# A change to a kernel

A Trainium2 kernel in Tile for eight cores. Each change is traced through the code before it is run; then its result is given, and at the end why.

## The inputs

From the reference program:

~~~python
D_MODEL = 1024
BATCH = 1
SEQ = 256
DEPTH = 2
N_A = DEPTH // 2
N_B = DEPTH - N_A
GLA_HEADS = 4
GLA_KD = D_MODEL // 2
GLA_VD = D_MODEL
GLA_DK = GLA_KD // GLA_HEADS
GLA_DV = GLA_VD // GLA_HEADS
GLA_RANK = 16
GLA_TAU = 16.0
GLA_CHUNK = 64
FOX_HEADS = 16
FOX_HEAD_DIM = 64
FOX_WIDTH = FOX_HEADS * FOX_HEAD_DIM
FOX_BLOCK = 128
D_FF = 2816
PLE_DIM = 256
LN_EPS = 1e-5
DEEPNORM_ALPHA = (2 * DEPTH) ** 0.25
DEEPNORM_BETA = (8 * DEPTH) ** -0.25
kernel_name = "yoco_gla_fox_macaron_deepnorm"
_drawn_inputs = setup_float32
def setup_float32(seed: int = 0) -> dict:
    key = jax.random.key(0)
    ks = jax.random.split(key, 32)
    f32 = jnp.float32
    def nrm(k, shape, fan_in, scale=1.0):
        return jax.random.normal(k, shape, f32) * (scale * fan_in ** -0.5)
    def gain(k, shape):
        return 1.0 + 0.02 * jax.random.normal(k, shape, f32)
    def bias(k, shape):
        return 0.02 * jax.random.normal(k, shape, f32)
    gla_in_width = 2 * GLA_KD + 2 * GLA_VD + GLA_RANK
    return {
        "x": jax.random.normal(ks[0], (BATCH, SEQ, D_MODEL), f32),
        "p": jax.random.normal(ks[1], (DEPTH, BATCH, SEQ, PLE_DIM), f32),
        "ffn1_w_in": nrm(ks[2], (DEPTH, D_MODEL, 2 * D_FF), D_MODEL),
        "ffn1_w_out": nrm(ks[3], (DEPTH, D_FF, D_MODEL), D_FF, DEEPNORM_BETA),
        "ln1_g": gain(ks[4], (DEPTH, D_MODEL)),
        "ln1_b": bias(ks[5], (DEPTH, D_MODEL)),
        "gla_w_in": nrm(ks[6], (N_A, D_MODEL, gla_in_width), D_MODEL),
        "gla_w_a2": nrm(ks[7], (N_A, GLA_RANK, GLA_KD), GLA_RANK),
        "gla_b_a": bias(ks[8], (N_A, GLA_KD)),
        "gla_gn_g": gain(ks[9], (N_A, GLA_VD)),
        "gla_gn_b": bias(ks[10], (N_A, GLA_VD)),
        "gla_w_o": nrm(ks[11], (N_A, GLA_VD, D_MODEL), GLA_VD, DEEPNORM_BETA),
        "fox_w_kvf": nrm(ks[12], (D_MODEL, 2 * FOX_WIDTH + FOX_HEADS), D_MODEL),
        "fox_b_f": 2.0 + 2.0 * jax.random.uniform(ks[13], (FOX_HEADS,), f32),
        "fox_w_in": nrm(ks[14], (N_B, D_MODEL, 2 * FOX_WIDTH), D_MODEL),
        "fox_w_o": nrm(ks[15], (N_B, FOX_WIDTH, D_MODEL), FOX_WIDTH, DEEPNORM_BETA),
        "ln2_g": gain(ks[16], (DEPTH, D_MODEL)),
        "ln2_b": bias(ks[17], (DEPTH, D_MODEL)),
        "ffn2_w_in": nrm(ks[18], (DEPTH, D_MODEL, 2 * D_FF), D_MODEL),
        "ffn2_w_out": nrm(ks[19], (DEPTH, D_FF, D_MODEL), D_FF, DEEPNORM_BETA),
        "ple_w_gate": nrm(ks[20], (DEPTH, D_MODEL, D_MODEL), D_MODEL),
        "ple_w_proj": nrm(ks[21], (DEPTH, PLE_DIM, D_MODEL), PLE_DIM, DEEPNORM_BETA),
        "ln3_g": gain(ks[22], (DEPTH, D_MODEL)),
        "ln3_b": bias(ks[23], (DEPTH, D_MODEL)),
    }
def setup_float32(seed=0):
    import zlib
    import numpy as np
    out = dict(_drawn_inputs(seed))
    spreads = {}
    factors = {'gla_w_a2': 2.913,
     'gla_b_a': 8.0,
     'gla_gn_g': 26.735,
     'gla_gn_b': 27.406,
     'fox_b_f': 30.576}
    for name, (base, spread) in spreads.items():
        noise = np.random.default_rng([zlib.crc32(name.encode()), seed]).standard_normal(out[name].shape)
        drawn = base * np.exp(spread * noise) if base else spread * noise
        out[name] = __import__('jax').numpy.asarray(drawn.astype(out[name].dtype))
    for name, factor in factors.items():
        out[name] = (out[name] * factor).astype(out[name].dtype)
    return out
def setup_inputs():
    return {k: jnp.asarray(v).astype(jnp.bfloat16) for k, v in setup_float32(0).items()}
~~~

## The kernel

This version passes the check below. Parts that the changes do not touch are left out, as marked.

~~~python
import heapq
from concourse import mybir
import concourse.bass as bass
from concourse.masks import make_identity, make_lower_triangular, make_upper_triangular
G = [list(range(8))]
AF = mybir.ActivationFunctionType
OP = mybir.AluOpType
BF = mybir.dt.bfloat16
F32 = mybir.dt.float32
I32 = mybir.dt.int32
CORES = ("core_a", "core_b", "hbm")
ALPHA = 4.0 ** 0.25
EPS = 1e-5
NEG = -1.0e9
OFF = 5.5
SETL, SETS = "natural_log_exp_and_others", "silu_and_others"
# ... lines 17 to 27 left out
class Kernel:
    def __init__(self, tc, ins, outs):
        self.tc, self.nc, self.ins, self.out = tc, tc.nc, ins, outs[0]
    def load(self, eng, out, in_):
        ins = eng.dma_start(out=out, in_=in_)
        lst = self.loads
        if eng is self.nc.sync and self.window and len(lst) >= self.window:
# ... lines 35 to 38 left out
        if eng is self.nc.sync:
# ... lines 40 to 51 left out
    def build(self):
        tc, nc, ins = self.tc, self.nc, self.ins
        self.loads, self.window = [], 8
        with tc.sbuf_pool(name="const", bufs=1) as cp, tc.sbuf_pool(name="work", bufs=2) as wp, \
                tc.psum_pool(name="psum", bufs=1) as pp:
            self.cp, self.wp, self.pp = cp, wp, pp
            T = lambda shape, dt, name: cp.tile(shape, dt, name=name)
# ... lines 59 to 63 left out
            for key in ("10", "20", "11", "21"):
                self.ffw[key] = T([128, 8, 2, 352], BF, f"ffw{key}")
                self.ffo[key] = T([128, 3, 1024], BF, f"ffo{key}")
            self.load_ffn("ffn1", 0, self.ffw["10"], self.ffo["10"])
            nc.scalar.dma_start(out=x_sb[1][:], in_=ins["x"][0, 128:256, :])
            self.lnp = T([128, 3, 2, 2, 8], BF, "lnp")
            for i in range(3):
                for j, c in enumerate("gb"):
                    self.load(nc.sync, self.lnp[:, i, j, :, :], ins[f"ln{i+1}_{c}"].rearrange("l (p k) -> p l k", p=128))
# ... lines 73 to 95 left out
            self.wgate = T([128, 2, 1024], BF, "wgate")
            self.wproj = T([128, 2, 256], BF, "wproj")
            self.p_sb = T([128, 2, 2, 256], BF, "p_sb")
            self.load(nc.sync, self.p_sb[:].rearrange("t l h n -> t (l h) n"), ins["p"].rearrange("l o (h t) n -> t (l o h) n", t=128))
            self.load(nc.sync, self.wproj[:], ins["ple_w_proj"].rearrange("l (p k) n -> p l (k n)", p=128))
            self.load(nc.sync, self.wgate[:, 0], ins["ple_w_gate"][0].rearrange("(p k) n -> p (k n)", p=128))
            self.load_ffn("ffn2", 0, self.ffw["20"], self.ffo["20"])
            fk = ins["fox_w_kvf"].rearrange("(p k) n -> p k n", p=128)
            fi = ins["fox_w_in"][0].rearrange("(p k) n -> p k n", p=128)
            self.fk = T([128, 8, 128], BF, "fk")
            self.fv = T([128, 8, 130], BF, "fv")
            self.fq = T([128, 8, 128], BF, "fq")
            self.fg = T([128, 8, 128], BF, "fg")
            self.fwo = T([128, 1024], BF, "fwo")
            self.bfr = T([128, 2], BF, "bfr")
            self.load(nc.sync, self.fv[:, :, 128:130], fk[:, :, bass.ds(self.pS * 2 + 2048, 2)])
            self.load(nc.sync, self.fv[:, :, 0:128], fk[:, :, bass.ds(self.pS * 128 + 1024, 128)])
            self.load(nc.sync, self.fk[:], fk[:, :, bass.ds(self.pS * 128, 128)])
            self.load(nc.sync, self.bfr[:], ins["fox_b_f"][bass.ds(self.pS * 2, 2)].unsqueeze(0).to_broadcast([128, 2]))
            self.load_ffn("ffn1", 1, self.ffw["11"], self.ffo["11"])
            self.load(nc.sync, self.fq[:], fi[:, :, bass.ds(self.pS * 128, 128)])
            self.load(nc.sync, self.fg[:], fi[:, :, bass.ds(self.pS * 128 + 1024, 128)])
            self.load(nc.sync, self.fwo[:], ins["fox_w_o"][0])
            self.load(nc.sync, self.wgate[:, 1], ins["ple_w_gate"][1].rearrange("(p k) n -> p (k n)", p=128))
            self.load_ffn("ffn2", 1, self.ffw["21"], self.ffo["21"])
            E = mybir.EngineType
            ORD = {E.PE, E.Activation, E.DVE, E.Pool}
            man = tc.manual_schedule(engines=ORD)
            man.__enter__()
            self.pV = nc.vector.partition_id()
            self.pT = nc.tensor.partition_id()
            warm = T([128, 512], BF, "warm")
            nc.vector.memset(warm[:], 0.0)
            self.ident = T([128, 128], BF, "ident")
            make_identity(nc, self.ident[:])
            self.ident2 = T([128, 3, 128], BF, "ident2")
            identf = T([128, 128], F32, "identf")
            nc.vector.tensor_copy(identf[:], self.ident[:])
            hi = float(1.4140625)
            nc.vector.tensor_scalar(self.ident2[:, 0, :], identf[:], hi, None, op0=OP.mult)
            nc.vector.tensor_scalar(self.ident2[:, 1, :], identf[:], ALPHA - hi, None, op0=OP.mult)
            nc.vector.tensor_scalar(self.ident2[:, 2, :], identf[:], 0.5, None, op0=OP.mult)
            self.own = T([128, 2, 128], BF, "own")
            nc.vector.memset(self.own[:], 0.0)
            nc.vector.tensor_copy(self.own[:, bass.ds(self.pV // 4, 1), :], self.ident2[:, 2:3, :])
            self.sel = T([128, 16], BF, "sel")
            self.selw = T([128, 4, 16], F32, "selw")
            iv = identf[:].rearrange("p (j t) -> p j t", t=16)
            nc.vector.tensor_tensor(self.selw[:], iv[:, 0:4, :], iv[:, 4:8, :], op=OP.add)
            nc.vector.tensor_tensor(self.selw[:, 0:2, :], self.selw[:, 0:2, :], self.selw[:, 2:4, :], op=OP.add)
            nc.vector.tensor_tensor(self.sel[:], self.selw[:, 0, :], self.selw[:, 1, :], op=OP.add)
            self.ones = T([128, 128], BF, "ones")
            nc.vector.memset(self.ones[:], 1.0 / 1024.0)
            self.one = T([1, 128], BF, "one")
            nc.vector.memset(self.one[:], 1.0)
            self.eps = T([128, 1], F32, "eps")
            nc.vector.memset(self.eps[:], EPS)
            self.zeros = T([128, 64], BF, "zeros")
            nc.vector.memset(self.zeros[:], 0.0)
            self.tri = T([128, 256], BF, "tri")
            nc.gpsimd.memset(self.tri[:], 1.0)
            nc.gpsimd.affine_select(out=self.tri[:, 0:128], in_=self.tri[:, 0:128], compare_op=OP.is_ge, fill=0.0,
                                    base=0, pattern=[[1, 128]], channel_multiplier=-1)
            self.neg = T([128, 128], BF, "neg")
            nc.gpsimd.memset(self.neg[:], 0.0)
            nc.gpsimd.affine_select(out=self.neg[:], in_=self.neg[:], compare_op=OP.is_ge, fill=NEG,
                                    base=0, pattern=[[-1, 128]], channel_multiplier=1)
            self.rmask = T([128, 128], F32, "rmask")
            nc.gpsimd.memset(self.rmask[:], 1.0)
            nc.gpsimd.memset(self.rmask[:, 0:1], 0.0)
            nc.gpsimd.memset(self.rmask[:, 64:65], 0.0)
            self.jV = (self.pV % 2) * 128
            self.lnf = T([128, 3, 2, 2, 8], F32, "lnf")
            self.gnf = T([128, 2], F32, "gnf")
            self.bff = T([128, 2], F32, "bff")
            self.a2a = [[T([128, 1024], BF, f"a2a{s}_{h}") for h in range(2)] for s in range(6)]
            self.ag = [[T([128, 8, 128], BF, f"ag{s}_{h}") for h in range(2)] for s in range(6)]
            shared = [t[:] for s in range(6) for h in range(2) for t in (self.a2a[s][h], self.ag[s][h])]
            self.kT = T([128, 256], BF, "kT")
            self.vS = [T([128, 128], BF, f"vS{h}") for h in range(2)]
            self.nl = T([128, 2, 2, 2], BF, "nl")
            self.fl = T([128, 2, 2], F32, "fl")
            self.gstate = T([128, 256], BF, "gstate")
            self.wz = T([128, 8, 128], BF, "wz")
            self.stage = [0, 0]
            man.__exit__(None, None, None)
            with tc.collective(replica_groups=G, shared_outs=shared, sems=24) as cc:
# ... lines 183 to 205 stand in the diff
        for k in range(8):
            nc.tensor.transpose(tp[:, k, :], self.wa[:, k, :], self.ident[:])
# ... lines 208 to 225 stand in the diff
            if k4 == 0:
                nc.vector.tensor_copy(x0[:, 0:4, :], ps[:])
# ... lines 228 to 264 stand in the diff
        def up(ps, j, b, k, start, stop):
            c = slice(b * 128, b * 128 + M[b])
            nc.tensor.matmul(ps[0:M[b], j, :], w[:, k, 0, c], xs(k), start=start, stop=False)
            nc.tensor.matmul(ps[0:M[b], j + 1, :], w[:, k, 1, c], xs(k), start=False, stop=stop)
        def act(ps, j, b):
            m = M[b]
            nc.scalar.activation(sil[b][0:m], ps[0:m, j, :], AF.Silu)
            nc.vector.scalar_tensor_tensor(hT[b][0:m], sil[b][0:m], 0.5, ps[0:m, j + 1, :], op0=OP.mult, op1=OP.mult)
        if first and h == 0:
# ... lines 274 to 385 stand in the diff
        sem = cc.sems[(s * 2 + h) * 2 + 1]
        ev = self.ag[s][h]
        n = cc.remote_dma_broadcast_einops(ev[:], xn[:].rearrange("p t k -> p (t k)"), remote_sem=sem, repeat="R p f -> S p R f")
        cc.wait_inc(sem, n, acquire=[ev[:]])
# ... lines 390 to 396 stand in the diff
        nc.scalar.activation(a[:], src, AF.Abs)
# ... lines 398 to 517 stand in the diff
            lf = self.sb([128, 2, 2], F32, "lf", h)
# ... lines 519 to 540 stand in the diff
            L = Ls[e]
            nc.tensor.matmul(L[:, 0:nk], nl[:, 0, e, 0:1].to_broadcast([128, 128]), self.tri[:, 0:nk], start=True, stop=False)
            nc.tensor.matmul(L[:, 0:nk], nl[:, 0, e, 1:2].to_broadcast([128, 128]), self.tri[:, 0:nk], **kw)
            if h == 1:
# ... lines 545 to 600 stand in the diff
            dst = o[:, :, z * 4:z * 4 + 4].rearrange("t p k -> t k p")
            if z == 0:
                nc.vector.tensor_copy(dst, ps[:])
# ... lines 604 to 609 stand in the diff
~~~

## The check

Each version is built for the chip and then run in the instruction-level simulator with its race detector on. The run must end, and the outputs must be finite and agree with the reference within bounds. A version can fail by a data race, a semaphore race, a deadlock, NaN or inf, wrong values, a read of memory that it has not written, or a refusal by the build. The simulator fills memory that was never written with NaN and refuses most reads of bytes that still belong to an earlier tile. Tile gives a tile its slot at its first write; tiles of one tag take their slots in the order in which the code first writes them, while other ready work may be reordered; a deadlock over slots is found when the kernel is built.

## Change 1, to the kernel above

~~~diff
--- before.py
+++ after.py
@@ -183,23 +183,51 @@
                 self.cc = cc
                 with tc.manual_schedule(engines=ORD):
                     nc.scalar.preload_act_table_set(SETS)
-                    wps = self.ps([128, 512], F32, "warmp", "T")
-                    for i in range(4):
-                        nc.tensor.matmul(wps[:], warm[:, 0:128], warm[:], start=True, stop=True)
+                    self.warm = warm
+                    self.fill(4)
                     self.x0, self.xown, self.xs = [None, None], [None, None], [None, None]
-                    self.merge([self.half(0), self.half(1), self.prep()], [0.0, OFF + 1.9, 6.5])
-    def merge(self, gens, starts):
-        q = [(s, i) for i, s in enumerate(starts)]
-        heapq.heapify(q)
-        while q:
-            t, i = heapq.heappop(q)
+                    self.merge([self.half(0), self.half(1), self.prep(), self.pprep()])
+    def merge(self, gens):
+        self.locks, self.ltime, self.free = {}, {}, {}
+        nxt = {}
+        for i, g in enumerate(gens):
+            nxt[i] = next(g)
+        while nxt:
+            best = None
+            for i, (eng, dur, ready, acq, pri) in nxt.items():
+                if any(self.locks.get(l, i) != i for l in acq):
+                    continue
+                st = max([ready, self.free.get(eng, 0.0)] + [self.ltime.get(l, 0.0) for l in acq])
+                if best is None or (st - pri, i) < best[0]:
+                    best = ((st - pri, i), st, i)
+            assert best is not None, (self.locks, nxt)
+            _, st, i = best
+            eng, dur, ready, acq, pri = nxt[i]
+            if eng == "PE" and "T" not in self.locks and self.free.get("PE", 0.0) > 5.0:
+                gap = st - max(self.free["PE"], self.ltime.get("T", 0.0))
+                if gap > 0.8:
+                    self.fill(min(int((gap - 0.3) / 0.27), 10))
+            for l in acq:
+                self.locks[l] = i
+            self.free[eng] = st + dur
+            self.cur = i
             try:
-                dt = next(gens[i])
-                heapq.heappush(q, (t + dt, i))
+                nxt[i] = gens[i].send(st + dur)
             except StopIteration:
-                pass
+                del nxt[i]
+    def fill(self, n):
+        ps = self.ps([128, 512], F32, "warmp", "T")
+        for i in range(n):
+            self.nc.tensor.matmul(ps[:], self.warm[:, 0:128], self.warm[:], start=True, stop=True)
+    def seg(self, eng, dur, ready, *acq, pri=0.0):
+        t = yield (eng, dur, ready, acq, pri)
+        return t
+    def rel(self, lock, t):
+        assert self.locks.pop(lock) == self.cur
+        self.ltime[lock] = t
     def prep(self):
         nc = self.nc
+        t = yield from self.seg("PE", 0.6, 12.0, "T")
         nc.vector.tensor_scalar(self.lnf[:, :, 0], self.lnp[:, :, 0], 0.375, None, op0=OP.mult)
         nc.vector.tensor_copy(self.lnf[:, :, 1], self.lnp[:, :, 1])
         tp = self.ps([16, 8, 128], BF, "wtp", "T")
@@ -208,18 +236,22 @@
         waT = self.sb([16, 8, 128], BF, "waT", 0)
         nc.vector.tensor_copy(waT[:], tp[:])
         nc.vector.tensor_copy(self.gnf[:], self.gn[:])
-        yield 0.8
+        self.rel("T", t + 0.7)
+        t += 0.9
         for z in range(2):
+            t = yield from self.seg("PE", 0.25, t, "T")
             wp = self.ps([128, 4, 128], F32, "wzp", "T")
             for k in range(4):
                 nc.tensor.matmul(wp[:, k, :], waT[:, z * 4 + k, :], self.wa2[0:16, :], start=True, stop=True)
             nc.scalar.copy(self.wz[:, z * 4:z * 4 + 4, :], wp[:])
-            yield 0.8
+            self.rel("T", t + 0.7)
     def half(self, h):
         nc, T = self.nc, lambda shape, dt, name: self.cp.tile(shape, dt, name=name)
         x0 = T([128, 8, 128], BF, f"x0T{h}")
         self.x0[h] = x0
+        t = 3.0 if h == 0 else 3.5
         for k4 in range(2):
+            t = yield from self.seg("PE", 0.3, t)
             ps = self.ps([128, 4, 128], BF, "xtp", f"{'XZ'[k4]}{h}")
             for k in range(4):
                 nc.tensor.transpose(ps[:, k, :], self.x_sb[h][:, k4 * 4 + k::8], self.ident[:])
@@ -228,37 +260,36 @@
             else:
                 nc.scalar.copy(x0[:, 4:8, :], ps[:])
         self.xs[h] = lambda k: x0[:, k, :]
-        yield 0.5
+        t += 0.7
         xo = T([128, 16, 8], BF, f"xown{h}")
         nc.vector.tensor_copy(xo[:].rearrange("p t k -> p k t"), x0[:, :, bass.ds(self.pV * 16, 16)])
         self.xown[h] = xo
-        yield from self.ffn(h, "10", first=True)
+        t = yield from self.ffn(h, "10", t, first=True)
         if h == 1:
-            self.nc.scalar.preload_act_table_set(SETL)
-        yield from self.reduce_ln(h, 0, 0, 0)
-        yield from self.gla(h)
+            nc.scalar.preload_act_table_set(SETL)
+        t = yield from self.reduce_ln(h, 0, 0, 0, t)
+        t = yield from self.gla(h, t)
         if h == 1:
-            self.nc.scalar.preload_act_table_set(SETS)
-        yield from self.reduce_ln(h, 1, 1, 0)
-        yield from self.ffn(h, "20", ple=0)
-        yield from self.reduce_ln(h, 2, 2, 0)
-        yield from self.ffn(h, "11", kvf=True)
-        yield from self.reduce_ln(h, 3, 0, 1)
-        yield from self.fox(h)
+            nc.scalar.preload_act_table_set(SETS)
+        t = yield from self.reduce_ln(h, 1, 1, 0, t)
+        t = yield from self.ffn(h, "20", t, ple=0)
+        t = yield from self.reduce_ln(h, 2, 2, 0, t)
+        t = yield from self.ffn(h, "11", t, kvf=True)
+        t = yield from self.reduce_ln(h, 3, 0, 1, t)
+        t = yield from self.fox(h, t)
         if h == 1:
-            self.nc.scalar.preload_act_table_set(SETS)
-        yield from self.reduce_ln(h, 4, 1, 1)
-        yield from self.ffn(h, "21", ple=1)
-        yield from self.reduce_ln(h, 5, 2, 1)
-        yield from self.store(h)
+            nc.scalar.preload_act_table_set(SETS)
+        t = yield from self.reduce_ln(h, 4, 1, 1, t)
+        t = yield from self.ffn(h, "21", t, ple=1)
+        t = yield from self.reduce_ln(h, 5, 2, 1, t)
+        yield from self.store(h, t)
     def ps(self, shape, dt, name, tag):
         return self.pp.tile(shape, dt, name=name, tag=tag, bufs=1)
     def sb(self, shape, dt, name, h):
         return self.wp.tile(shape, dt, name=name, tag=name + f"_{h}", bufs=1)
-    def ffn(self, h, key, ple=None, first=False, kvf=False):
+    def ffn(self, h, key, t, ple=None, first=False, kvf=False):
         nc = self.nc
         w, wo, xs = self.ffw[key], self.ffo[key], self.xs[h]
-        sil, hT = [None] * 3, [None] * 3
         M = (128, 128, 96)
         sil = [self.sb([128, 128], F32, f"sil{b}", h) for b in range(3)]
         hT = [self.sb([128, 128], BF, f"hT{b}", h) for b in range(3)]
@@ -274,112 +305,122 @@
             X = self.ps([128, 4, 128], F32, "ffx", f"X{h}")
             Z = self.ps([128, 2, 128], F32, "ffz", f"Z{h}")
             for k in range(8):
+                if k % 2 == 0:
+                    t = yield from self.seg("PE", 0.85, max(t, 3.7 + 1.1 * (k // 2)), pri=1.0)
                 up(Z, 0, 1, k, k == 0, k == 7)
                 for b in ((0, 2) if k < 7 else (2, 0)):
                     up(X, b, b, k, k + b == 0, k == 7 and b == 0)
-                if k % 2:
-                    yield 1.0
             act(Z, 0, 1)
             act(X, 0, 0)
-            yield 0.6
             act(X, 2, 2)
             order = (1, 0, 2)
         else:
             for b in range(3):
-                ps = self.ps([128, 2, 128], F32, "ffx", f"{'XZX'[b]}{h}")
                 for k in range(8):
+                    if k % 4 == 0:
+                        t = yield from self.seg("PE", 0.5, max(t, 7.8 if first else 0))
+                    if k == 0:
+                        ps = self.ps([128, 2, 128], F32, "ffx", f"{'XZX'[b]}{h}")
                     up(ps, 0, b, k, k == 0, k == 7)
                 act(ps, 0, b)
-                yield 0.9
             order = (0, 1, 2)
+        tu = t
         if ple is not None:
-            pl = self.ple(h, ple)
-            yield 0.3
+            t, pl = yield from self.ple(h, ple, t)
         if kvf:
-            self.kvf_f(h)
-        Y = [self.ps([128, 512], F32, f"Y{n}", f"Y{n}") for n in range(2)]
+            t = yield from self.kvf_f(h, t)
         for i, b in enumerate(order):
+            rdy = [max(t, tu - 0.2), max(t, tu), max(t, tu + 0.75)][i]
+            t = yield from self.seg("PE", 0.5, rdy, "Y")
+            if i == 0:
+                Y = [self.ps([128, 512], F32, f"Y{n}", f"Y{n}") for n in range(2)]
             if i == 2 and ple is not None:
                 for n in range(2):
                     nc.tensor.matmul(Y[n][:, bass.ds((self.pT % 4) * 128, 128)], self.own[:, n, :], pl[:], start=False, stop=False)
             for n in range(2):
                 nc.tensor.matmul(Y[n][:], hT[b][0:M[b]], wo[0:M[b], b, n * 512:(n + 1) * 512], start=(i == 0), stop=(i == 2))
-            yield 0.45
         if kvf and h == 1:
             nc.scalar.preload_act_table_set(SETL)
-        yield from self.evac_send(h, Y)
+        t = yield from self.evac_send(h, Y, t)
         if kvf:
-            self.kvf(h)
-    def ple(self, h, l):
+            yield from self.kvf(h, t)
+        return t
+    def ple(self, h, l, t):
         nc = self.nc
         xs = self.xs[h]
-        pT = self.sb([128, 2, 128], BF, "pT", h)
-        tp = self.ps([128, 2, 128], BF, "ptp", "T")
+        t = yield from self.seg("PE", 0.7, t, "T")
+        zp = self.ps([128, 2, 128], F32, "zp", "T")
+        for k in range(8):
+            nc.tensor.matmul(zp[:, 0, :], xs(k), self.wgate[:, l, k * 128:(k + 1) * 128], start=(k == 0), stop=False)
         for kb in range(2):
-            nc.tensor.transpose(tp[:, kb, :], self.p_sb[:, l, h, kb::2], self.ident[:])
-        nc.vector.tensor_copy(pT[:], tp[:])
-        zp = self.ps([128, 2, 128], F32, "zp", "T")
-        for k in range(8):
-            nc.tensor.matmul(zp[:, 0, :], xs(k), self.wgate[:, l, k * 128:(k + 1) * 128], start=(k == 0), stop=(k == 7))
-        for kb in range(2):
-            nc.tensor.matmul(zp[:, 1, :], pT[:, kb, :], self.wproj[:, l, kb * 128:(kb + 1) * 128], start=(kb == 0), stop=(kb == 1))
+            nc.tensor.matmul(zp[:, 1, :], self.ptT[l][h][:, kb, :], self.wproj[:, l, kb * 128:(kb + 1) * 128], start=False, stop=(kb == 1))
         th = self.sb([128, 128], F32, "plth", h)
         nc.scalar.activation(th[:], zp[:, 0, :], AF.Tanh, scale=0.5)
         pl = self.sb([128, 128], BF, "pl", h)
         nc.vector.scalar_tensor_tensor(pl[:], th[:], 1.0, zp[:, 1, :], op0=OP.add, op1=OP.mult)
-        return pl
-    def evac_send(self, h, Y):
+        self.rel("T", t + 0.75)
+        return t, pl
+    def evac_send(self, h, Y, t):
         nc, cc = self.nc, self.cc
         s = self.stage[h]
         part = self.sb([128, 1024], BF, f"part", h)
+        t = yield from self.seg("DVE", 0.6, t + 0.05, pri=0.2)
         nc.vector.tensor_copy(part[:, 0:512], Y[0][:])
         nc.scalar.copy(part[:, 512:1024], Y[1][:])
         sem = cc.sems[(s * 2 + h) * 2]
         recv = self.a2a[s][h]
         n = cc.remote_dma_broadcast_einops(recv[:], part[:], remote_sem=sem, rearrange="R (S t) f -> S (R t) f")
         cc.wait_inc(sem, n, acquire=[recv[:]])
-        yield 0.6
-    def reduce_ln(self, h, s, i, l):
+        self.rel("Y", t + 0.1)
+        return t + 0.15 + 1.4
+    def reduce_ln(self, h, s, i, l, t):
         nc, cc = self.nc, self.cc
         recv = self.a2a[s][h]
+        yield from self.seg("PE", 0.15, t - 1.3, "S")
         S = self.ps([128, 160], F32, "lnS", "S")
         xo = self.xown[h][:].rearrange("p t k -> p (t k)")
         nc.tensor.matmul(S[:, 0:128], self.ident2[:, 0, :], xo, start=True, stop=False)
         nc.tensor.matmul(S[:, 0:128], self.ident2[:, 1, :], xo, start=False, stop=False)
-        yield 1.4
+        t = yield from self.seg("PE", 0.2, t, pri=0.25)
         for k in range(8):
             nc.tensor.matmul(S[:, k:128:8], recv[:, k::8], self.sel[:], start=False, stop=(k == 7))
-        yield 0.3
         rr = self.sb([128, 2, 128], BF, "rr", h)
+        t = yield from self.seg("DVE", 0.53, t + 0.15, pri=0.25)
         nc.vector.tensor_copy(rr[:, 0, :], S[:, 0:128])
         nc.vector.tensor_tensor(rr[:, 1, :], S[:, 0:128], rr[:, 0, :], op=OP.mult)
-        yield 0.5
+        t = yield from self.seg("PE", 0.25, t + 0.1, pri=0.25)
         st = S[:, 128:160].rearrange("p (a t) -> p a t", a=2)
         for k in range(8):
             nc.tensor.matmul(st, self.ones[:], rr[:, :, k::8], start=(k == 0), stop=(k == 7))
-        yield 0.4
         bc = lambda a: a.unsqueeze(2).to_broadcast([128, 16, 8])
         bk = lambda a: a.unsqueeze(1).to_broadcast([128, 16, 8])
         q = self.sb([128, 6, 16], F32, "lnq", h)
-        t0, v, y0, t, w, p = (q[:, j, :] for j in range(6))
+        t0, v, y0, w1, w, p = (q[:, j, :] for j in range(6))
         y = self.sb([128, 16], F32, "lny", h)
         d = self.sb([128, 16, 8], F32, "lnd", h)
         dg = self.sb([128, 16, 8], F32, "lndg", h)
         mu = self.sb([128, 16], F32, "lnmu", h)
-        nc.vector.tensor_copy(mu[:], st[:, 0])
-        nc.vector.tensor_tensor(t0, mu[:], mu[:], op=OP.mult)
-        nc.vector.scalar_tensor_tensor(v, st[:, 1], EPS, t0, op0=OP.add, op1=OP.subtract)
-        nc.vector.tensor_tensor(d[:], S[:, 0:128].rearrange("p (t k) -> p t k", k=8), bc(mu[:]), op=OP.subtract)
-        yield 0.5
-        nc.vector.tensor_scalar(y0.bitcast(I32), v.bitcast(I32), -0.5, 1597463007.0, op0=OP.mult, op1=OP.add)
-        nc.vector.tensor_tensor(t, y0, y0, op=OP.mult)
-        nc.vector.tensor_tensor(dg[:], d[:], bk(self.lnf[:, i, 0, l, :]), op=OP.mult)
-        nc.vector.tensor_tensor(w, t, v, op=OP.mult)
-        yield 0.6
-        nc.vector.scalar_tensor_tensor(p, w, -10.0 / 3.0, w, op0=OP.add, op1=OP.mult)
-        nc.vector.scalar_tensor_tensor(y[:], p, 5.0, y0, op0=OP.add, op1=OP.mult)
-        yield 0.4
-        nc.vector.tensor_tensor(d[:], dg[:], bc(y[:]), op=OP.mult)
+        V = nc.vector
+        ops = [
+            (0.09, lambda: V.tensor_copy(mu[:], st[:, 0])),
+            (0.21, lambda: V.tensor_tensor(t0, mu[:], mu[:], op=OP.mult)),
+            (0.21, lambda: V.scalar_tensor_tensor(v, st[:, 1], EPS, t0, op0=OP.add, op1=OP.subtract)),
+            (0.20, lambda: V.tensor_tensor(d[:], S[:, 0:128].rearrange("p (t k) -> p t k", k=8), bc(mu[:]), op=OP.subtract)),
+            (0.09, lambda: V.tensor_scalar(y0.bitcast(I32), v.bitcast(I32), -0.5, 1597463007.0, op0=OP.mult, op1=OP.add)),
+            (0.20, lambda: V.tensor_tensor(w1, y0, y0, op=OP.mult)),
+            (0.20, lambda: V.tensor_tensor(dg[:], d[:], bk(self.lnf[:, i, 0, l, :]), op=OP.mult)),
+            (0.09, lambda: V.tensor_tensor(w, w1, v, op=OP.mult)),
+            (0.21, lambda: V.scalar_tensor_tensor(p, w, -10.0 / 3.0, w, op0=OP.add, op1=OP.mult)),
+            (0.21, lambda: V.scalar_tensor_tensor(y[:], p, 5.0, y0, op0=OP.add, op1=OP.mult)),
+            (0.33, lambda: V.tensor_tensor(d[:], dg[:], bc(y[:]), op=OP.mult)),
+        ]
+        t += 0.12
+        for j, (dt, f) in enumerate(ops):
+            t = yield from self.seg("DVE", dt, t, pri=0.3)
+            f()
+            if j == 3:
+                self.rel("S", t + 0.1)
+        t = yield from self.seg("DVE", 0.33, t, pri=0.3)
         xn = self.cp.tile([128, 16, 8], BF, name=f"xn{s}_{h}")
         nc.vector.tensor_tensor(xn[:], d[:], bk(self.lnf[:, i, 1, l, :]), op=OP.add)
         self.xown[h] = xn
@@ -390,7 +431,7 @@
         evf = ev[:].rearrange("p r f -> p (r f)")
         self.xs[h] = lambda k: evf[:, k::8]
         self.stage[h] = s + 1
-        yield 0.6 + 1.4
+        return t + 1.45
     def softplus_na(self, src, shape, h, name):
         nc = self.nc
         a = self.sb(shape, F32, name + "a", h)
@@ -398,120 +439,139 @@
         nc.scalar.activation(a[:], a[:], AF.Exp, scale=-1.0)
         nc.scalar.activation(a[:], a[:], AF.Ln, bias=1.0)
         return a
-    def gla(self, h):
+    def gla(self, h, t):
         nc, xs = self.nc, self.xs[h]
-        X, Z, TT = f"X{h}", f"Z{h}", "T"
+        X, Z = f"X{h}", f"Z{h}"
+        t = yield from self.seg("PE", 0.55, t)
         zr = self.ps([128, 2, 128], F32, "zr", X)
         nc.tensor.matmul(zr[:, 0, :], self.ba[:], self.one[:], start=True, stop=False)
         for k in range(8):
             nc.tensor.matmul(zr[:, 0, :], self.wz[:, k, :], xs(k), start=False, stop=False)
+        t = yield from self.seg("PE", 0.5, t)
         for k in range(8):
             nc.tensor.matmul(zr[:, 1, :], self.gr[:, k, :], xs(k), start=False, stop=(k == 7))
-        yield 0.95
         la = self.sb([128, 2, 128], F32, "la", h)
+        tz = yield from self.seg("ACT", 1.2, t + 0.15)
         a = self.softplus_na(zr[:], [128, 2, 128], h, "gl")
+        t = yield from self.seg("PE", 0.5, t)
         qkv = self.ps([128, 4, 128], F32, "gqk", Z)
         qk, vp = qkv[:, 0:2, :], qkv[:, 2:4, :].rearrange("p a b -> p (a b)")
         for k in range(8):
             nc.tensor.matmul(qk[:, 0, :], self.gq[:, k, :], xs(k), start=(k == 0), stop=False)
+        t = yield from self.seg("PE", 0.5, t)
         for k in range(8):
             nc.tensor.matmul(qk[:, 1, :], self.gk[:, k, :], xs(k), start=False, stop=(k == 7))
-        yield 0.9
+        t = yield from self.seg("PE", 0.9, t)
         for k in range(8):
             nc.tensor.matmul(vp, xs(k), self.gv[:, k, :], start=(k == 0), stop=(k == 7))
+        tv = t
+        t = yield from self.seg("DVE", 0.35, tz + 0.1)
         nc.vector.scalar_tensor_tensor(la[:], zr[:], 0.0, a[:], op0=OP.min, op1=OP.subtract)
-        yield 0.4
+        t = yield from self.seg("DVE", 0.32, t + 0.13)
         c = self.sb([128, 128], F32, "gc", h)
         nc.vector.tensor_tensor_scan(c[:], self.rmask[:], la[:, 0, :], 0.0, op0=OP.mult, op1=OP.add)
         sg = self.sb([128, 128], F32, "gsg", h)
         nc.scalar.activation(sg[:], la[:, 1, :], AF.Exp)
-        yield 0.4
+        te = yield from self.seg("ACT", 0.42, t + 0.15)
         E = [self.sb([128, 128], F32, f"gE{j}", h) for j in range(3)]
         l16 = self.sb([128, 2], F32, "gl16", h)
         nc.vector.tensor_scalar(l16[:], c[:, 63::64], 1.0 / 16, None, op0=OP.mult)
         v = self.sb([128, 256], BF, "gv", h)
-        nc.vector.tensor_copy(v[:], vp)
         nc.scalar.activation(E[0][:], c[:], AF.Exp, scale=1.0 / 16)
         nc.scalar.activation(E[1][:], c[:], AF.Exp, scale=-1.0 / 16)
-        yield 0.45
+        yield from self.seg("DVE", 0.33, tv + 0.1)
+        nc.vector.tensor_copy(v[:], vp)
         nchunk = 2 if h == 0 else 1
         for j in range(nchunk):
             nc.scalar.activation(E[2][:, j * 64:(j + 1) * 64], c[:, j * 64:(j + 1) * 64], AF.Exp, bias=l16[:, j:j + 1], scale=-1.0 / 16)
         qd = self.sb([128, 128], BF, "gqd", h)
         ki = self.sb([128, 128], BF, "gki", h)
         ks = self.sb([128, 128], BF, "gks", h)
+        t = yield from self.seg("DVE", 0.4, te)
         nc.vector.scalar_tensor_tensor(qd[:], qk[:, 0, :], 128.0 ** -0.5, E[0][:], op0=OP.mult, op1=OP.mult)
         nc.vector.tensor_tensor(ki[:], qk[:, 1, :], E[1][:], op=OP.mult)
-        yield 0.4
         W = 64 * nchunk
+        t = yield from self.seg("DVE", 0.2, t + 0.1)
         nc.vector.tensor_tensor(ks[:, 0:W], qk[:, 1, 0:W], E[2][:, 0:W], op=OP.mult)
-        sr = self.sb([128, 2, 128], F32, "gsr", h)
-        nc.vector.tensor_tensor(sr[:, 0, :], zr[:, 1, :], sg[:], op=OP.mult)
-        at = self.ps([128, 128], F32, "gat", TT)
+        t = yield from self.seg("PE", 0.15, t + 0.1, "T", pri=0.2)
+        at = self.ps([128, 128], F32, "gat", "T")
         nc.tensor.matmul(at[64:128, 0:64], self.zeros[:], qd[:, 0:64], start=True, stop=True)
         nc.tensor.matmul(at[0:64, 0:64], ki[:, 0:64], qd[:, 0:64], start=True, stop=True)
         nc.tensor.matmul(at[64:128, 64:128], ki[:, 64:128], qd[:, 64:128], start=True, stop=True)
         nc.tensor.matmul(at[0:64, 64:128], ks[:, 0:64], qd[:, 64:128], start=True, stop=True)
-        yield 0.35
+        t = yield from self.seg("DVE", 0.2, t + 0.1, pri=0.2)
         aT = self.sb([128, 128], BF, "gaT", h)
         nc.vector.tensor_tensor(aT[:], at[:], self.tri[:, 0:128], op=OP.mult)
+        self.rel("T", t + 0.1)
         if h == 1:
             q3 = self.sb([128, 64], BF, "gq3", h)
             nc.vector.tensor_scalar(q3[:], qd[:, 64:128], E[0][:, 63:64], None, op0=OP.mult)
-        nc.vector.tensor_scalar(sr[:, 1, :], sr[:, 0, :], self.gnf[:, 1:2], None, op0=OP.mult)
-        nc.vector.tensor_scalar(sr[:, 0, :], sr[:, 0, :], self.gnf[:, 0:1], None, op0=OP.mult)
-        yield 0.3
+        sr = self.sb([128, 2, 128], F32, "gsr", h)
+        nc.vector.tensor_tensor(sr[:, 0, :], zr[:, 1, :], sg[:], op=OP.mult)
+        t = yield from self.seg("PE", 0.25, t + 0.35 + 0.15 * h, pri=0.2)
         o = self.ps([128, 256], F32, "go", X)
         nc.tensor.matmul(o[:], aT[:], v[:], start=True, stop=(h == 0))
         if h == 1:
             nc.tensor.matmul(o[0:64, :], qd[:, 0:64], self.gstate[:], start=False, stop=True)
             nc.tensor.matmul(o[64:128, :], q3[:], self.gstate[:], start=False, stop=True)
-        yield 0.35
+        t = yield from self.seg("DVE", 0.33, t + 0.12, pri=0.2)
         bs = self.sb([128, 6], F32, "gbs", h)
         nc.vector.bn_stats(bs[:], o[:])
+        t = yield from self.seg("DVE", 0.08, t + 0.12, pri=0.2)
         mv = self.sb([128, 2], F32, "gmv", h)
         nc.vector.bn_aggr(mv[:], bs[:])
-        yield 0.6
+        t = yield from self.seg("ACT", 0.45, t + 0.12, pri=0.2)
         y = self.sb([128, 1], F32, "gny", h)
         nc.scalar.activation(y[:], mv[:, 1:2], AF.Ln, bias=self.eps[:])
         nc.scalar.activation(y[:], y[:], AF.Exp, scale=-0.5)
-        yield 0.6
+        nc.vector.tensor_scalar(sr[:, 1, :], sr[:, 0, :], self.gnf[:, 1:2], None, op0=OP.mult)
+        nc.vector.tensor_scalar(sr[:, 0, :], sr[:, 0, :], self.gnf[:, 0:1], None, op0=OP.mult)
+        t = yield from self.seg("DVE", 0.33, t + 0.12, pri=0.2)
         on = self.sb([128, 128], BF, "gon", h)
         nc.vector.tensor_scalar(on[:], o[:, bass.ds(self.jV, 128)], mv[:, 0:1], y[:], op0=OP.subtract, op1=OP.mult)
-        yield 0.3
-        tp = self.ps([128, 128], BF, "gtp", TT)
+        t = yield from self.seg("PE", 0.1, t + 0.12, "T", pri=0.2)
+        tp = self.ps([128, 128], BF, "gtp", "T")
         nc.tensor.transpose(tp[:], on[:], self.ident[:])
-        yield 0.2
+        t = yield from self.seg("DVE", 0.53, t + 0.12, pri=0.2)
         t1 = self.sb([128, 128], F32, "gt1", h)
         nc.vector.tensor_tensor(t1[:], tp[:], sr[:, 0, :], op=OP.mult)
         og = self.sb([128, 128], BF, "gog", h)
         nc.vector.tensor_tensor(og[:], t1[:], sr[:, 1, :], op=OP.add)
-        yield 0.55
+        self.rel("T", t)
+        t = yield from self.seg("PE", 0.5, t + 0.1, "Y", pri=0.2)
         Y = [self.ps([128, 512], F32, f"Y{n}", f"Y{n}") for n in range(2)]
         for n in range(2):
             nc.tensor.matmul(Y[n][:], og[:], self.gwo[:, n * 512:(n + 1) * 512], start=True, stop=True)
-        yield 0.45
-        yield from self.evac_send(h, Y)
+        t = yield from self.evac_send(h, Y, t)
         if h == 0:
+            u = yield from self.seg("DVE", 0.25, t - 1.4)
             kst = self.sb([128, 128], BF, "gkst", h)
             nc.vector.tensor_scalar(kst[:, 0:64], ks[:, 0:64], E[0][:, 127:128], None, op0=OP.mult)
             nc.vector.tensor_copy(kst[:, 64:128], ks[:, 64:128])
+            u = yield from self.seg("PE", 0.1, u + 0.1)
             tk = self.ps([128, 128], BF, "gtk", Z)
             nc.tensor.transpose(tk[:], kst[:], self.ident[:])
+            u = yield from self.seg("DVE", 0.15, u + 0.1)
             kT = self.sb([128, 128], BF, "gkT", h)
             nc.vector.tensor_copy(kT[:], tk[:])
+            u = yield from self.seg("PE", 0.12, u + 0.1)
             gs = self.ps([128, 256], F32, "gs", Z)
             nc.tensor.matmul(gs[:], kT[:], v[:], start=True, stop=True)
             nc.vector.tensor_copy(self.gstate[:], gs[:])
-    def kvf_f(self, h):
+            self.have_state = True
+        return t
+    def kvf_f(self, h, t):
         nc, xs = self.nc, self.xs[h]
         if h == 0:
             nc.vector.tensor_copy(self.bff[:], self.bfr[:])
+        t = yield from self.seg("PE", 0.25, t, "T")
         fp = self.ps([128, 2], F32, "ffp", "T")
         for k in range(8):
             nc.tensor.matmul(fp[:], xs(k), self.fv[:, k, 128:130], start=(k == 0), stop=(k == 7))
         nc.vector.tensor_tensor(self.fl[:, h, :], fp[:], self.bff[:], op=OP.add)
-    def kvf(self, h):
+        self.rel("T", t + 0.3)
+        return t
+    def kvf(self, h, t):
         nc, xs = self.nc, self.xs[h]
         if h == 1:
             a = self.softplus_na(self.fl[:], [128, 2, 2], h, "fl_")
@@ -519,22 +579,28 @@
             nc.vector.scalar_tensor_tensor(lf[:], self.fl[:], 0.0, a[:], op0=OP.min, op1=OP.subtract)
             nc.vector.tensor_scalar(self.nl[:, :, :, 0], lf[:], -1.0, None, op0=OP.mult)
             nc.vector.scalar_tensor_tensor(self.nl[:, :, :, 1], lf[:], -1.0, self.nl[:, :, :, 0], op0=OP.mult, op1=OP.subtract)
+            self.have_nl = True
+        yield from self.seg("PE", 0.5, t - 2.1)
         kv = self.ps([128, 256], F32, "fkv", f"Z{h}")
         for k in range(8):
             nc.tensor.matmul(kv[:, 128:256], xs(k), self.fv[:, k, 0:128], start=(k == 0), stop=False)
+        yield from self.seg("PE", 0.5, t - 1.6)
         for k in range(8):
             nc.tensor.matmul(kv[:, 0:128], self.fk[:, k, :], xs(k), start=False, stop=(k == 7))
         nc.scalar.copy(self.vS[h][:], kv[:, 128:256])
         nc.scalar.copy(self.kT[:, h * 128:(h + 1) * 128], kv[:, 0:128])
-    def fox(self, h):
+    def fox(self, h, t):
         nc, xs = self.nc, self.xs[h]
         nk = 128 * (h + 1)
         nl = self.nl
+        t = yield from self.seg("PE", 0.5, t, "T")
         qg = self.ps([128, 2, 128], F32, "fqg", "T")
         for k in range(8):
             nc.tensor.matmul(qg[:, 0, :], self.fq[:, k, :], xs(k), start=(k == 0), stop=(k == 7))
         qT = self.sb([128, 128], BF, "fqT", h)
+        tq = yield from self.seg("DVE", 0.2, t + 0.1)
         nc.vector.tensor_scalar(qT[:], qg[:, 0, :], 0.125, None, op0=OP.mult)
+        t = yield from self.seg("PE", 0.5, t)
         Ls = [self.ps([128, 256], F32, f"fL{e}", f"{'XZ'[e]}{h}") for e in range(2)]
         kw = dict(start=False, stop=False)
         for e in range(2):
@@ -545,56 +611,77 @@
                 for z in range(2):
                     nc.tensor.matmul(L[:, 128:256], nl[:, 1, e, z:z + 1].to_broadcast([128, 128]), self.tri[:, 0:128], **kw)
             nc.tensor.matmul(L[:, nk - 128:nk], self.ident[:], self.neg[:], **kw)
+        t = yield from self.seg("PE", 0.2, max(t, tq + 0.1))
         for e in range(2):
             nc.tensor.matmul(Ls[e][:, 0:nk], qT[e * 64:(e + 1) * 64, :], self.kT[e * 64:(e + 1) * 64, 0:nk], start=False, stop=True)
-        yield 1.3
+        tl = t
+        tg = yield from self.seg("PE", 0.5, t)
         for k in range(8):
             nc.tensor.matmul(qg[:, 1, :], self.fg[:, k, :], xs(k), start=(k == 0), stop=(k == 7))
-        nm = self.sb([128, 2], F32, "fnm", h)
+        nm = [self.sb([128, 1], F32, f"fnm{e}", h) for e in range(2)]
+        t = yield from self.seg("DVE", 0.5, tl + 0.1)
         for e in range(2):
-            nc.vector.tensor_reduce(nm[:, e:e + 1], Ls[e][:, 0:nk], axis=mybir.AxisListType.X, op=OP.max, negate=True)
-        yield 0.4
+            nc.vector.tensor_reduce(nm[e][:], Ls[e][:, 0:nk], axis=mybir.AxisListType.X, op=OP.max, negate=True)
         P = [self.sb([128, 256], BF, f"fP{e}", h) for e in range(2)]
         rs = [self.sb([128, 1], F32, f"frs{e}", h) for e in range(2)]
         rc = [self.sb([128, 1], F32, f"frc{e}", h) for e in range(2)]
         Pn = [self.sb([128, 256], BF, f"fPn{e}", h) for e in range(2)]
+        t = yield from self.seg("ACT", 0.65, t)
         for e in range(2):
-            nc.scalar.activation(P[e][:, 0:nk], Ls[e][:, 0:nk], AF.Exp, bias=nm[:, e:e + 1], accum_out=rs[e][:])
-        yield 0.6
+            nc.scalar.activation(P[e][:, 0:nk], Ls[e][:, 0:nk], AF.Exp, bias=nm[e][:], accum_out=rs[e][:])
+        t = yield from self.seg("DVE", 0.5, t - 0.1)
         for e in range(2):
             nc.vector.reciprocal(rc[e][:], rs[e][:])
             nc.vector.tensor_scalar(Pn[e][:, 0:nk], P[e][:, 0:nk], rc[e][:], None, op0=OP.mult)
-        yield 0.4
+        ta = yield from self.seg("ACT", 0.75, max(tg + 0.1, t - 0.5))
+        a = self.softplus_na(qg[:, 1, :], [128, 128], h, "fg_")
         nb = nk // 128
+        t = yield from self.seg("PE", 0.12 * nb, t + 0.1)
         tp = self.ps([128, 2, nb, 128], BF, "ftp", f"X{h}")
         PT = self.sb([128, 2, nb, 128], BF, "fPT", h)
         for e in range(2):
             for b in range(nb):
                 nc.tensor.transpose(tp[:, e, b, :], Pn[e][:, b * 128:(b + 1) * 128], self.ident[:])
+        t = yield from self.seg("DVE", 0.2 + 0.15 * nb, t + 0.1)
         nc.vector.tensor_copy(PT[:], tp[:])
-        a = self.softplus_na(qg[:, 1, :], [128, 128], h, "fg_")
-        lg = self.sb([128, 128], F32, "flg", h)
-        nc.vector.scalar_tensor_tensor(lg[:], qg[:, 1, :], 0.0, a[:], op0=OP.min, op1=OP.subtract)
-        sg = self.sb([128, 128], F32, "fsg", h)
-        nc.scalar.activation(sg[:], lg[:], AF.Exp)
-        yield 0.6
+        t = yield from self.seg("PE", 0.12 * nb, t + 0.1)
         oT = self.ps([128, 128], F32, "foT", f"Z{h}")
         for e in range(2):
             for b in range(nb):
                 nc.tensor.matmul(oT[e * 64:(e + 1) * 64, :], self.vS[b][:, e * 64:(e + 1) * 64], PT[:, e, b, :], start=(b == 0), stop=(b == nb - 1))
-        yield 0.3
+        tb = yield from self.seg("DVE", 0.2, ta + 0.1)
+        lg = self.sb([128, 128], F32, "flg", h)
+        nc.vector.scalar_tensor_tensor(lg[:], qg[:, 1, :], 0.0, a[:], op0=OP.min, op1=OP.subtract)
+        sg = self.sb([128, 128], F32, "fsg", h)
+        self.rel("T", tb)
+        nc.scalar.activation(sg[:], lg[:], AF.Exp)
+        t = yield from self.seg("DVE", 0.2, max(t + 0.1, tb + 0.4))
         og = self.sb([128, 128], BF, "fog", h)
         nc.vector.tensor_tensor(og[:], sg[:], oT[:], op=OP.mult)
-        yield 0.35
+        t = yield from self.seg("PE", 0.5, t + 0.1, "Y")
         Y = [self.ps([128, 512], F32, f"Y{n}", f"Y{n}") for n in range(2)]
         for n in range(2):
             nc.tensor.matmul(Y[n][:], og[:], self.fwo[:, n * 512:(n + 1) * 512], start=True, stop=True)
-        yield 0.45
-        yield from self.evac_send(h, Y)
-    def store(self, h):
+        t = yield from self.evac_send(h, Y, t)
+        return t
+    def pprep(self):
+        nc = self.nc
+        self.ptT = [[None, None], [None, None]]
+        for l, t in ((0, 21.0), (1, 55.0)):
+            for h in range(2):
+                t = yield from self.seg("PE", 0.12, t, "T")
+                pT = self.cp.tile([128, 2, 128], BF, name=f"ptT{l}{h}")
+                self.ptT[l][h] = pT
+                tp = self.ps([128, 2, 128], BF, "ptp", "T")
+                for kb in range(2):
+                    nc.tensor.transpose(tp[:, kb, :], self.p_sb[:, l, h, kb::2], self.ident[:])
+                nc.vector.tensor_copy(pT[:], tp[:])
+                self.rel("T", t + 0.4)
+    def store(self, h, t):
         nc, xs = self.nc, self.xs[h]
         o = self.sb([128, 128, 8], BF, "part", h)
         for z in range(2):
+            t = yield from self.seg("PE", 0.25, t)
             ps = self.ps([128, 4, 128], BF, "stp", f"{'XZ'[z]}{h}")
             for k in range(4):
                 nc.tensor.transpose(ps[:, k, :], xs(z * 4 + k), self.ident[:])
@@ -604,6 +691,5 @@
             else:
                 nc.scalar.copy(dst, ps[:])
         nc.sync.dma_start(out=self.out[0, h * 128:(h + 1) * 128, :], in_=o[:].rearrange("t p k -> t (p k)"))
-        yield 1.0
 def kernel(tc, ins, outs):
     Kernel(tc, ins, outs).build()
~~~

### Trace

1. Hunks in order.
- The `warmp` matmuls move into `fill` (PSUM tag `T`). `merge` becomes a list scheduler with locks `T`, `S`, `Y`, and `pprep` joins the generators.
- `prep` gains `seg("PE", 0.6, 12.0, "T")` ahead of its writes of `lnf`, `gnf`, `wz`.
- `half` and `ffn` take explicit times, and the Y tiles are created under lock `Y`.
- `ple` reads `self.ptT` and packs `zp` into one start group.
- `evac_send` and `reduce_ln` take times; the DVE ops become a list of lambdas, each behind its own `seg`.
- `gla`, `kvf_f`, `kvf`, `fox` are re-segmented; `fnm` splits in two; `have_state` and `have_nl` are set.
- `pprep` writes `ptT`; `store` gets a `seg`.

2. How does `merge` fix program order? The code after a `yield` runs when its segment is picked. The pick minimises `(st - pri, i)`, with `st = max([ready, self.free.get(eng, 0.0)] + ...)`. Equal keys go to the lower index: half 0, half 1, prep (2), pprep (3). Inside `manual_schedule` the emission order is each listed engine's order, and a producer in one generator must be picked before a consumer in another. The diff has no data wait in `merge`.

3. Cross-generator values are `lnf`, `wz`, `gnf` (prep); `ptT` (pprep); `gstate` (half 0 to half 1); `nl` (half 1 to half 0). `have_state` and `have_nl` are only assigned in the printed lines, so they guard nothing. Each case depends on modelled time.

4. `lnf`: is its write picked before the first read? The writes stand in `prep` after its first `seg`: `nc.vector.tensor_scalar(self.lnf[:, :, 0], ...)`. The first read is op j=6 of `reduce_ln(0, 0, 0, 0)`: `dg = d * bk(self.lnf[:, i, 0, l, :])`. The loop is run by hand.

5. Start. h0 transposes 3.0–3.3 and 3.3–3.6, then t = 4.3. Its up segments carry pri 1.0: 4.3–5.15, 5.15–6.0, 6.0–6.85, 7.0–7.85. Their keys 3.3, 4.15, 5.0, 6.0 beat h1's 3.6, 5.15, 6.0, 6.85. Then the Y segments run 7.85–8.35, 8.35–8.85, 8.85–9.35, each tying with h1 and won by index 0. Evacuation has key 9.2 and runs 9.4–10.0 on DVE. It returns 10.0 + 0.15 + 1.4 = 11.55.

6. h1 transposes 9.35–9.65 and 9.65–9.95, then t = 10.65. h0's `S` segment is ready at 11.55 − 1.3 = 10.25 and runs to 10.40. h1's ffn runs 10.65–11.15 and 11.15–11.65 (key 11.15 against h0's 11.30). h0's receive matmuls, key 11.65 − 0.25 = 11.40, run 11.65–11.85. Gaps stay at or below 0.3, so no `fill` happens here.

7. prep is ready at 12.0. h1 goes 11.85–12.35 because its key 11.85 is below 12.0. h0's `rr` runs on DVE 12.0–12.53. At PE time 12.35 h1 and prep have the same `st`, because both equal `free["PE"]`; index 1 beats index 2, so h1 runs to 12.85. h0's statistics matmuls (ready 12.63, st 12.85, key 12.60) then run to 13.10.

8. h0's DVE list starts at 13.10 + 0.12 = 13.22 with pri 0.3.
- j=0 is 13.22–13.31 (key 12.92); j=1 is 13.31–13.52 (key 13.01).
- h1, key 13.10, ties prep and wins: 13.10–13.60.
- j=2 has key 13.22 and ends 13.73; j=3 has key 13.43, ends 13.93 and releases `S`.
- j=4 would have key 13.63. h1's sixth ffn segment and prep both have 13.60; h1 wins again and runs to 14.10.
- Now prep's key is 14.10. j=4 (13.63) ends 14.02; j=5 (13.72) ends 14.22; j=6 has st 14.22, key 13.92.

9. 13.92 is below 14.10, so j=6 is emitted while prep has not passed its first `seg`. Could another line have written `lnf`? Its tile is created by `self.lnf = T([128, 3, 2, 2, 8], F32, "lnf")`, the DMA loads fill `lnp`, and the only printed writes of `lnf` are the two in `prep`. At 14.10 h1's first Y segment ties prep and wins as well, so the final `lnf[:, i, 1, l, :]` read is likely early too. The model contains no chip timing, so this order is fixed at every build. `dg` therefore multiplies by bytes nobody has written, and on the in-order DVE queue the write comes later. This suspicion goes through to a fault.

10. Remaining places. `ptT[0]` at 21.0: h0's LN ends near 16 and adds 1.45; gla and another LN follow, so `ple` comes well after 21. `wz`: prep can go once h1's Y segments end near 15.6, leaving its `wz` segments around 17, close to gla(0)'s first segment; this is a second thin margin. `gstate`: h1 evacuates near 16.25 against h0's 10.0, a lag of about 6, while the state lands roughly 4.7 after go(0); plausible. `nl` is similar, with fox(0) around 7 to 8 after evac(0).

11. Locks: can they deadlock? `fox` releases `T` before asking for `Y`; `gla` does so too; `ple` and `kvf_f` release `T` before the Y loop. A holder of `S` asks only for engines. No cycle appears. `fill` runs only with `"T" not in self.locks`, after the former tile's readers were emitted.

12. `zp`: `start=(k == 0)` on half 0 clears the bank's bits, and half 1 with `start=False` overwrites where bits are clear, as the Trainium skill's PSUM page states. `ptT` is written by a DVE copy from a bf16 PSUM transpose, which is a legal read. The split `fnm` tiles are written before the Exp reads them.

13. Weighing: the early `lnf` read is certain under the scheduler's own arithmetic and lies in the first layer norm. The others are margins further on. The forecast is failure by reading never-written memory; NaN downstream would be the same fault seen later.

Verdict before the run: it reads memory that it has not written, or goes out of bounds (chance of passing: 8 in 100).

### Result

The version read memory that it had not written, or went out of bounds.

~~~text
concourse.bass_interp.WorkerFailure: Worker process crashed during simulation: 1 (exit code 1), 2 (exit code 1), 3 (exit code 1), 4 (exit code 1), 6 (exit code 1), 7 (exit code 1), 8 (exit code 1)
Worker 1 raised RuntimeError: Attempt to read data for sbuf tensor lnf_255 (id: 49) accessed memory that's uninitialized
(The other workers' errors are in this exception's `raised`, and on stderr.)
~~~

## Trying a fix

Steps 8 and 9 found it: worker 1's uninitialized `lnf_255` is the `lnf` read at j=6 before `prep` writes it. A repair that does not rest on modelled times must order producers explicitly. `wz` slips too (17.04 against 17.10); `ptT`, `gstate` and `nl` rest on margins, so all get gates.

~~~diff
--- before.py
+++ after.py
@@ -189,5 +189,6 @@
                     self.merge([self.half(0), self.half(1), self.prep(), self.pprep()])
     def merge(self, gens):
-        self.locks, self.ltime, self.free = {}, {}, {}
+        self.locks = {"lnf": 2, "wz": 2, "ptT0": 3, "ptT1": 3, "gstate": 0, "nl": 1}
+        self.ltime, self.free = {}, {}
         nxt = {}
         for i, g in enumerate(gens):
@@ -226,9 +227,14 @@
         assert self.locks.pop(lock) == self.cur
         self.ltime[lock] = t
+    def gate(self, name, t):
+        t = yield from self.seg("gate", 0.0, t, name)
+        self.rel(name, t)
+        return t
     def prep(self):
         nc = self.nc
-        t = yield from self.seg("PE", 0.6, 12.0, "T")
+        t = yield from self.seg("PE", 0.6, 6.5, "T", pri=0.5)
         nc.vector.tensor_scalar(self.lnf[:, :, 0], self.lnp[:, :, 0], 0.375, None, op0=OP.mult)
         nc.vector.tensor_copy(self.lnf[:, :, 1], self.lnp[:, :, 1])
+        self.rel("lnf", t)
         tp = self.ps([16, 8, 128], BF, "wtp", "T")
         for k in range(8):
@@ -240,5 +246,5 @@
         t += 0.9
         for z in range(2):
-            t = yield from self.seg("PE", 0.25, t, "T")
+            t = yield from self.seg("PE", 0.25, t, "T", pri=0.5)
             wp = self.ps([128, 4, 128], F32, "wzp", "T")
             for k in range(4):
@@ -246,4 +252,5 @@
             nc.scalar.copy(self.wz[:, z * 4:z * 4 + 4, :], wp[:])
             self.rel("T", t + 0.7)
+        self.rel("wz", t + 0.7)
     def half(self, h):
         nc, T = self.nc, lambda shape, dt, name: self.cp.tile(shape, dt, name=name)
@@ -268,4 +275,5 @@
         if h == 1:
             nc.scalar.preload_act_table_set(SETL)
+        t = yield from self.gate("lnf", t)
         t = yield from self.reduce_ln(h, 0, 0, 0, t)
         t = yield from self.gla(h, t)
@@ -349,4 +357,5 @@
         nc = self.nc
         xs = self.xs[h]
+        t = yield from self.gate(f"ptT{l}", t)
         t = yield from self.seg("PE", 0.7, t, "T")
         zp = self.ps([128, 2, 128], F32, "zp", "T")
@@ -443,4 +452,5 @@
         nc, xs = self.nc, self.xs[h]
         X, Z = f"X{h}", f"Z{h}"
+        t = yield from self.gate("wz", t)
         t = yield from self.seg("PE", 0.55, t)
         zr = self.ps([128, 2, 128], F32, "zr", X)
@@ -509,4 +519,6 @@
         sr = self.sb([128, 2, 128], F32, "gsr", h)
         nc.vector.tensor_tensor(sr[:, 0, :], zr[:, 1, :], sg[:], op=OP.mult)
+        if h == 1:
+            t = yield from self.gate("gstate", t)
         t = yield from self.seg("PE", 0.25, t + 0.35 + 0.15 * h, pri=0.2)
         o = self.ps([128, 256], F32, "go", X)
@@ -559,5 +571,5 @@
             nc.tensor.matmul(gs[:], kT[:], v[:], start=True, stop=True)
             nc.vector.tensor_copy(self.gstate[:], gs[:])
-            self.have_state = True
+            self.rel("gstate", u)
         return t
     def kvf_f(self, h, t):
@@ -580,5 +592,5 @@
             nc.vector.tensor_scalar(self.nl[:, :, :, 0], lf[:], -1.0, None, op0=OP.mult)
             nc.vector.scalar_tensor_tensor(self.nl[:, :, :, 1], lf[:], -1.0, self.nl[:, :, :, 0], op0=OP.mult, op1=OP.subtract)
-            self.have_nl = True
+            self.rel("nl", t - 1.0)
         yield from self.seg("PE", 0.5, t - 2.1)
         kv = self.ps([128, 256], F32, "fkv", f"Z{h}")
@@ -594,4 +606,6 @@
         nk = 128 * (h + 1)
         nl = self.nl
+        if h == 0:
+            t = yield from self.gate("nl", t)
         t = yield from self.seg("PE", 0.5, t, "T")
         qg = self.ps([128, 2, 128], F32, "fqg", "T")
@@ -678,4 +692,5 @@
                 nc.vector.tensor_copy(pT[:], tp[:])
                 self.rel("T", t + 0.4)
+        self.rel(f"ptT{l}", t)
     def store(self, h, t):
         nc, xs = self.nc, self.xs[h]
~~~

Each named lock starts with its producer, so no reader is picked before the write is emitted, and `prep` now starts at 6.5. Readers hold none of `T`, `S`, `Y` at a gate, so no cycle is seen. One slip is possible: the `ptT` release must run once per layer. Wrong indentation there would leave `ptT0` locked and trip the assertion in `merge`. A hidden numerical or race fault in the rewritten attention is the other risk. Chance of passing: 62 in 100.

The patched version was refused by the build.

~~~text
AssertionError: ({'ptT0': 3, 'nl': 1}, {0: ('gate', 0.0, 41.64000000000001, ('ptT0',), 0.0), 1: ('gate', 0.0, 49.96000000000003, ('ptT0',), 0.0)})
~~~

### A second try, on top of the first

The run shows that the first try's patch was slipped: the build now stops at `assert best is not None` in `merge`, before the simulation, so its effect on `lnf` is untested. The message lists `ptT0` still held by 3, which is `pprep`, and both halves (0 and 1) waiting at their gates at 41.64 and 49.96. `pprep` is absent from `nxt`, so it has ended. The line `self.rel(f"ptT{l}", t)` of the first try stands at the indentation of `for l, t in ...`, after that loop. It therefore runs once, with `l` equal to 1, and releases only `ptT1`. The release has to run once per layer, after both `ptT` tiles of that layer are written. `nl` held by 1 is only a consequence: half 1 has not reached `kvf`.

~~~diff
--- before.py
+++ after.py
@@ -692,5 +692,5 @@
                 nc.vector.tensor_copy(pT[:], tp[:])
                 self.rel("T", t + 0.4)
-        self.rel(f"ptT{l}", t)
+            self.rel(f"ptT{l}", t + 0.4)
     def store(self, h, t):
         nc, xs = self.nc, self.xs[h]
~~~

Each layer's lock is now released once, by generator 3, after its two copies are emitted. Half 0 then passes to fox and waits for `nl` holding none of `T`, `S`, `Y`, so half 1 can reach `kvf` and release it. The locks `lnf`, `wz` and `gstate` are already gone from the message. What remains is the untested simulation: values and races in the rewritten attention, and DVE or PE order between halves. Chance of passing: 80 in 100.

The patched version passed the check.

The run confirms that the once-per-layer release removes the refusal and that the gated kernel passes; it was not run on a chip. The first forecast's "`prep` now starts at 6.5" is false: 6.5 is its ready time, and the replay starts it at 7.85. In the replay that earlier `prep` alone already puts both `lnf` writes before every `lnf` read; the `lnf` gate makes the order hold whatever the modelled times are. No run tested the earlier `prep` or any gate alone. `kT`, `vS`, `fl` and `bff` still pass ungated.

## Why change 1 failed

The rule comes from the code: inside `manual_schedule` the order in which `merge` resumes generators is the instruction order of each engine listed in `ORD`. Before the change both `lnf` writes stood ahead of `prep`'s first `yield`, resumed at 6.5, while half 0 reached `dg` at about 10.15. A chip would be harmed: the Trainium skill's PSUM page calls the VectorE queue strict FIFO, so `dg` would multiply by stale bytes.

The trace in hindsight. Steps 4 to 9 decided it; their arithmetic recounts correctly, and "likely early" in step 9 is in fact certain: the `lnf[:, i, 1, l, :]` segment has key 14.96 against prep's 15.10.

Step 3's list of cross-generator values is incomplete: `kT`, `vS`, `fl` and `bff` also pass from half 0 to half 1.

Step 10 errs with "a second thin margin". Prep runs 15.60–16.20, so its first `wz` segment is ready at 17.10; half 0's layer norm ends at 15.59 and `gla` is ready at 17.04. `gla(0)` would read `wz` unwritten, a second fault that no run showed. The patched version excludes it by its `wz` gate.

Step 11 errs with "`fill` runs only with" the lock test: `self.fill(4)` before `merge` has none; harmless.

The runs leave step 10's `gstate` and `nl` guesses about the ungated version unsettled, since the patched version gates both. Step 9 rested partly on left-out lines for other `lnf` writers; the message supports it.

To carry over. When a hand-written scheduler fixes engine order from modelled times, check for each value passed between generators that the writer is emitted before the first reader, replaying the keys and tie-breaks, because a later tie can starve the writer.
